# A change to a kernel

A Trainium2 kernel in raw Bass. Each change is traced through the code before it is run; then its result is given, and at the end why.

## The inputs

From the reference program:

~~~python
D_MODEL = 1024
BATCH = 1
SEQ = 512
DEPTH = 2
CHUNK = 64
Q_BLOCK = 128
D_FF = 2816
EPS = 1e-6
ROPE_BASE = 10000.0
ROPE_DIM = 32
MLA_HEADS = 8
MLA_Q_RANK = 256
MLA_KV_RANK = 128
MLA_NOPE = 64
MLA_ROPE = ROPE_DIM
MLA_V = 64
GLA_HEADS = 4
GLA_DK = 32
GLA_DV = 64
GLA_GATE_RANK = 16
GLA_TAU = 16.0
RET_HEADS = 4
RET_DK = ROPE_DIM
RET_DV = 64
MLA_WIDTH = MLA_HEADS * MLA_V
GLA_WIDTH = GLA_HEADS * GLA_DV
RET_WIDTH = RET_HEADS * RET_DV
MIX_WIDTH = MLA_WIDTH + GLA_WIDTH + RET_WIDTH
IN_SPLITS = (
    MLA_Q_RANK, MLA_KV_RANK, MLA_ROPE,
    GLA_HEADS * GLA_DK, GLA_HEADS * GLA_DK, GLA_WIDTH,
    GLA_GATE_RANK, GLA_WIDTH,
    RET_HEADS * RET_DK, RET_HEADS * RET_DK, RET_WIDTH,
    RET_WIDTH,
)
D_IN = sum(IN_SPLITS)
kernel_name = "hybrid_mla_gla_retention_macaron"
_drawn_inputs = setup_inputs
def setup_inputs(seed: int = 0) -> dict:
    key = jax.random.key(seed)
    ks = jax.random.split(key, 24)
    f32 = jnp.float32
    nrm = lambda k, shape, fan_in: jax.random.normal(k, shape, f32) * (fan_in ** -0.5)
    gain = lambda k, n: 1.0 + 0.02 * jax.random.normal(k, (DEPTH, n), f32)
    x = jax.random.normal(ks[0], (BATCH, SEQ, D_MODEL), f32)
    offset = jax.random.randint(ks[1], (BATCH, 1), 0, SEQ, dtype=jnp.int32)
    positions = offset + jnp.arange(SEQ, dtype=jnp.int32)[None, :]
    return {
        "x": x,
        "positions": positions,
        "ffn1_pre_g": gain(ks[2], D_MODEL),
        "ffn1_post_g": gain(ks[3], D_MODEL),
        "ffn1_w_gate": nrm(ks[4], (DEPTH, D_MODEL, D_FF), D_MODEL),
        "ffn1_w_up": nrm(ks[5], (DEPTH, D_MODEL, D_FF), D_MODEL),
        "ffn1_w_down": nrm(ks[6], (DEPTH, D_FF, D_MODEL), D_FF),
        "mix_pre_g": gain(ks[7], D_MODEL),
        "mix_post_g": gain(ks[8], D_MODEL),
        "w_in": nrm(ks[9], (DEPTH, D_MODEL, D_IN), D_MODEL),
        "mla_q_norm_g": gain(ks[10], MLA_Q_RANK),
        "mla_w_q_up": nrm(ks[11], (DEPTH, MLA_Q_RANK, MLA_HEADS * (MLA_NOPE + MLA_ROPE)), MLA_Q_RANK),
        "mla_kv_norm_g": gain(ks[12], MLA_KV_RANK),
        "mla_w_kv_up": nrm(ks[13], (DEPTH, MLA_KV_RANK, MLA_HEADS * (MLA_NOPE + MLA_V)), MLA_KV_RANK),
        "gla_w_gate_up": nrm(ks[14], (DEPTH, GLA_GATE_RANK, GLA_HEADS * GLA_DK), GLA_GATE_RANK),
        "gla_b_gate": 0.1 * jax.random.normal(ks[15], (DEPTH, GLA_HEADS * GLA_DK), f32),
        "gla_norm_g": gain(ks[16], GLA_DV),
        "ret_norm_g": gain(ks[17], RET_DV),
        "w_out": nrm(ks[18], (DEPTH, MIX_WIDTH, D_MODEL), MIX_WIDTH),
        "ffn2_pre_g": gain(ks[19], D_MODEL),
        "ffn2_post_g": gain(ks[20], D_MODEL),
        "ffn2_w_gate": nrm(ks[21], (DEPTH, D_MODEL, D_FF), D_MODEL),
        "ffn2_w_up": nrm(ks[22], (DEPTH, D_MODEL, D_FF), D_MODEL),
        "ffn2_w_down": nrm(ks[23], (DEPTH, D_FF, D_MODEL), D_FF),
    }
def setup_inputs(seed=0):
    import zlib
    import numpy as np
    out = dict(_drawn_inputs(seed))
    spreads = {}
    factors = {'mla_q_norm_g': 8.0,
     'mla_kv_norm_g': 7.035,
     'gla_norm_g': 14.664,
     'ret_norm_g': 15.744,
     'ffn2_pre_g': 3.818,
     'ffn2_post_g': 5.538}
    for name, (base, spread) in spreads.items():
        noise = np.random.default_rng([zlib.crc32(name.encode()), seed]).standard_normal(out[name].shape)
        drawn = base * np.exp(spread * noise) if base else spread * noise
        out[name] = __import__('jax').numpy.asarray(drawn.astype(out[name].dtype))
    for name, factor in factors.items():
        out[name] = (out[name] * factor).astype(out[name].dtype)
    return out
~~~

## The kernel

This version passes the check below. Parts that the changes do not touch are left out, as marked.

~~~python
from contextlib import ExitStack
import concourse.bass as bass
from concourse import mybir
ALU = mybir.AluOpType
ACT = mybir.ActivationFunctionType
F32 = mybir.dt.float32
F32R = mybir.dt.float32r
I32 = mybir.dt.int32
AX_X = mybir.AxisListType.X
P = 128
SEQ = 512
D = 1024
DT = D // P
DEPTH = 2
FF = 2816
FT = FF // P
CHUNK = 64
NCHUNK = SEQ // CHUNK
BLK = SEQ // P
EPS = 1e-6
TAU = 16.0
HEADS = 8
NOPE, ROPE, DV = 64, 32, 64
QK = NOPE + ROPE
QR, KVR = 256, 128
GH, DK = 4, 32
GV = GH * DV
GATE_RANK = 16
MASKED = -3.0e38
FFN_PAIRS = FT + FT // 2
IN_PAIRS, OUT_PAIRS = 8, 4
MIX_PAIRS = IN_PAIRS + OUT_PAIRS
PAIRS = 2 * FFN_PAIRS + MIX_PAIRS
SLAB = 8 * P
SQUARES = 2 * DT - 1
NORMS = 8
G_PRE = (0, 16, 32)
G_POST = (8, 24, 40)
G_Q, G_KV, G_GLA, G_RET = 48, 50, 51, 52
GAINS = 53
C_ID = 0
C_TRI = C_ID + P
C_ROT = C_TRI + P
C_DEC = C_ROT + P
C_LOW = C_DEC + GH * P
C_QDEC = C_LOW + CHUNK
C_KDEC = C_QDEC + CHUNK
C_CDEC = C_KDEC + CHUNK
C_SIGN = C_CDEC + 1
C_TWICE = C_SIGN + 1
C_HSEL = C_TWICE + 64
C_INV = C_HSEL + 2
CONSTS = C_INV + 1
X_ORDER = [0, 1, 2, 3, 4, 5, 6, 7]
F_ORDER = [4, 5, 6, 7, 0, 1, 2, 3]
TWO_PI = 6.283185307179586
C1 = 6.28125
C2 = 0.0019350051879882812
C3 = TWO_PI - C1 - C2
ROUND = 12582912.0
QK_BANK, LIN_BANKS, OUT_BANK = 0, (1, 6), 7
RING = (2, 3, 4, 5)
STEPS = HEADS * BLK
AHEAD = 3
LIN_STEP = 3
NORM_STEP = LIN_STEP + 3 * BLK
GATE_STEP = NORM_STEP + 5
DVE_STEPS = 123
ACT_STEPS = 2
def hybrid_trunk(nc, x_in, positions, stream, gains_in, w_q_up, w_kv_up, w_gate_up, b_gate, consts, out):
    ctx = ExitStack()
    with ctx:
        def sb(name, shape, dt=F32, stack=ctx):
            return stack.enter_context(nc.sbuf_tensor(name, shape, dt))
        per_layer, ahead = {}, {}
        def sem(name, times, before=0):
            made = ctx.enter_context(nc.semaphore(name))
            per_layer[made], ahead[made] = times, before
            return made
        def counter(layer):
            def due(semaphore, n):
                return layer * per_layer[semaphore] + n + ahead[semaphore]
            return due
        ps = ctx.enter_context(nc.psum_tensor("ps", [P, 8, 512], F32))
# ... lines 85 to 91 left out
        xH = sb("xH", [P, DT, SEQ], F32R)
        xL = sb("xL", [P, DT, SEQ], F32R)
        raw = sb("raw", [P, 2, 2 * SLAB])
        WH = sb("WH", [P, 2, 2 * SLAB], F32R)
        WL = sb("WL", [P, 2, 2 * SLAB], F32R)
        rstd_x = sb("rstd_x", [P, SEQ])
        f_last = sb("f_last", [P, SEQ])
        gate3 = sb("gate3", [P, SEQ])
        gate = sb("gate", [P, SEQ])
        up = sb("up", [P, SEQ])
        xg = [gate, up]
        sq = sb("sq", [P, 2, SEQ])
        acc = sb("acc", [P, SEQ])
        ident = sb("ident", [P, P])
        ones = sb("ones", [P, 1])
# ... lines 107 to 118 left out
        share = sb("share", [P, 4])
# ... lines 120 to 122 left out
        mq = sb("mq", [P, 2, SEQ])
        ckv = sb("ckv", [P, SEQ])
        krgg = sb("krgg", [P, SEQ])
        heads = sb("heads", [P, 4, SEQ])
        gq, gk, rq, rk = (heads[:, t, :] for t in range(4))
        v_tok = sb("v_tok", [P, BLK, 2 * GV])
        gates = [gate, up, f_last, gate3]
        cos = sb("cos", [P, SEQ])
        sin = sb("sin", [P, SEQ])
        wq = sb("wq", [P, 2, HEADS * P])
        wkv = sb("wkv", [P, HEADS * (NOPE + DV)])
        wgu = sb("wgu", [P, GH * DK])
        bias = sb("bias", [P, GH * DK])
# ... lines 136 to 163 left out
        wH_ready = sem("wH_ready", PAIRS)
        wL_ready = sem("wL_ready", PAIRS)
        pair_done = sem("pair_done", PAIRS, 2)
# ... lines 167 to 170 left out
        x_ready = sem("x_ready", 3 * DT, DT)
        gains_ready = sem("gains_ready", 1, 1)
        first_gains_ready = sem("first_gains_ready", 1, 1)
        xH_ready = sem("xH_ready", 3 * DT)
        xL0_ready = sem("xL0_ready", 3)
        xL_ready = sem("xL_ready", 3 * (DT - 1))
        sq_ready = sem("sq_ready", 6 * DT)
        sq_used = sem("sq_used", 3 * SQUARES)
        f_last_kept = sem("f_last_kept", 3)
        f_ready = sem("f_ready", 3 * (DT - 1))
        f_normed = sem("f_normed", 3 * DT)
        col_ready = sem("col_ready", NORMS)
        mean_ready = sem("mean_ready", NORMS)
        rstd_ready = sem("rstd_ready", NORMS)
        spread_ready = sem("spread_ready", NORMS)
        o_spread = sem("o_spread", 3)
        spread_kept = sem("spread_kept", 3)
# ... lines 188 to 192 left out
        dve_step = sem("dve_step", DVE_STEPS)
# ... lines 194 to 234 left out
        gatedL_ready = sem("gatedL_ready", 4)
        headsH_ready = sem("headsH_ready", HEADS // 2)
        headsL_ready = sem("headsL_ready", HEADS // 2)
# ... lines 238 to 255 left out
        def _(sp):
            sp.dma_start(raw[:, 0, :], stream[0]).then_inc(landed[0], 16)
            sp.dma_start(gains_all[:], gains_in.rearrange("l p g -> p l g")).then_inc(gains_landed, 16)
            for c in range(4):
                sp.dma_start(x[:, 2 * c:2 * c + 2, :], x_in[:, 2 * c:2 * c + 2, :]).then_inc(x_landed[c], 16)
            sp.dma_start(raw[:, 1, :], stream[1]).then_inc(landed[1], 16)
            sp.dma_start(ident[:], consts[:, C_ID:C_ID + P]).then_inc(ident_landed, 16)
            for c in range(4):
                sp.wait_ge(x_landed[c], 16)
                sp.sem_inc(x_ready, 2)
            with sp.Fori(1, DEPTH * PAIRS // 2) as m:
                for slot in range(2):
                    sp.wait_ge(wH_ready, 2 * m + (slot - 1))
                    sp.wait_ge(wL_ready, 2 * m + (slot - 1))
                    sp.dma_start(raw[:, slot, :], stream[2 * m + slot]).then_inc(landed[slot], 16)
            sp.wait_ge(wH_ready, DEPTH * PAIRS - 1)
            sp.wait_ge(wL_ready, DEPTH * PAIRS - 1)
            sp.dma_start(raw[:, 0, :], stream[0]).then_inc(landed[0], 16)
            for n, k in enumerate(X_ORDER):
                sp.wait_ge(x_ready, ahead[x_ready] + DEPTH * per_layer[x_ready] - DT + n + 1)
                sp.dma_start(out[:, k, :], x[:, k, :]).then_inc(out_stored, 16)
            sp.wait_ge(out_stored, 16 * DT)
        @block.tensor
        def _(pe):
            mm = nc.tensor.matmul
            pe.sem_inc(pair_done, 2)
            pe.wait_ge(start_ready, 1)
            pe.wait_ge(ident_landed, 16)
            def three(dst, wh, wl, xh, xl, start, stop):
                mm(dst, wh, xh, start=start, stop=False)
                mm(dst, wh, xl, start=False, stop=False)
                return mm(dst, wl, xh, start=False, stop=stop)
            with pe.Fori(0, DEPTH) as layer:
                due = counter(layer)
                def first_pair(p, slot, banks, stage):
                    pe.wait_ge(wH_ready, due(wH_ready, p + 1))
                    pe.wait_ge(wL_ready, due(wL_ready, p + 1))
                    for n, k in enumerate(X_ORDER):
                        pe.wait_ge(xH_ready, due(xH_ready, DT * stage + n + 1))
                        for j in range(2):
                            at = j * SLAB + k * P
                            mm(ps[:, banks[j], :], WH[:, slot, at:at + P], xH[:, k, :], start=n == 0, stop=False)
                            mm(ps[:, banks[j], :], WL[:, slot, at:at + P], xH[:, k, :], start=False, stop=False)
                        if n == 0:
                            pe.wait_ge(xL0_ready, due(xL0_ready, stage + 1))
                        else:
                            pe.wait_ge(xL_ready, due(xL_ready, (DT - 1) * stage + n))
                        for j in range(2):
                            at = j * SLAB + k * P
                            last = mm(ps[:, banks[j], :], WH[:, slot, at:at + P], xL[:, k, :],
                                      start=False, stop=n == DT - 1)
                    last.then_inc(pair_done, 1)
                def tiles_pair(p, slot, banks, widths=(P, P), spread_norm=None):
                    pe.wait_ge(wH_ready, due(wH_ready, p + 1))
                    pe.wait_ge(wL_ready, due(wL_ready, p + 1))
                    for n, k in enumerate(X_ORDER):
                        if n == DT // 2 and spread_norm is not None:
                            spread(spread_norm, 6)
                        for j in range(2):
                            at = j * SLAB + k * P
                            last = three(ps[0:widths[j], banks[j], :], WH[:, slot, at:at + widths[j]],
                                         WL[:, slot, at:at + widths[j]], xH[:, k, :], xL[:, k, :],
                                         n == 0, n == DT - 1)
                    last.then_inc(pair_done, 1)
                def columns(bank, squares):
                    pe.wait_ge(sq_used, due(sq_used, squares))
                    for c in range(BLK):
                        last = mm(ps[:, bank, c:c + 1], acc[:, c * P:(c + 1) * P], ones[:], start=True, stop=True)
                    last.then_inc(col_ready, 1)
                def spread(norm, bank):
                    pe.wait_ge(rstd_ready, due(rstd_ready, norm + 1))
                    for c in range(BLK):
                        last = mm(ps[:, bank, c * P:(c + 1) * P], rstd[:, c:c + 1].broadcast_to([P, P]), ident[:],
                                  start=True, stop=True)
                    last.then_inc(spread_ready, 1)
                def down_pair(p, slot, moving, first, last_pair, scaled=None):
                    pe.wait_ge(wH_ready, due(wH_ready, p + 1))
                    pe.wait_ge(wL_ready, due(wL_ready, p + 1))
                    for d in F_ORDER:
                        if scaled is not None and d == 0:
                            pe.wait_ge(gu_scaled, due(gu_scaled, scaled))
                        for j in range(2):
                            at = j * SLAB + d * P
                            h, l = moving[j]
                            last = three(ps[:, d, :], WH[:, slot, at:at + P], WL[:, slot, at:at + P], h, l,
                                         first and j == 0, last_pair and j == 1)
                        if last_pair and d != F_ORDER[-1]:
                            last.then_inc(f_ready, 1)
                    last.then_inc(pair_done, 1)
                def ffn(stage, f_stage, base, norm):
                    slot = base % 2
                    first_pair(base, slot, (0, 7), stage)
                    tiles_pair(base + 1, 1 - slot, (2, 3))
                    columns(6, SQUARES * stage + DT)
                    tiles_pair(base + 2, slot, (4, 5), spread_norm=norm)
                    with pe.Fori(1, FT // 2 - 1) as i:
                        for j in range(2):
                            pe.wait_ge(gu_scaled, due(gu_scaled, FT * f_stage + 2 * i + j))
                            tiles_pair(base + 2 * i + 1 + j, (slot + 1 + j) % 2, (2 * j, 2 * j + 1))
                    pe.wait_ge(gu_scaled, due(gu_scaled, FT * (f_stage + 1) - 2))
                    tiles_pair(base + FT - 1, 1 - slot, (0, 1))
                    pe.wait_ge(spread_kept, due(spread_kept, stage + 1))
                    def hidden(j, f):
                        pe.wait_ge(hH_ready, due(hH_ready, FT * f_stage + f + 2))
                        pe.wait_ge(hL_ready, due(hL_ready, FT * f_stage + f + 2))
                        return [(hH[:, f + a, :], hL[:, f + a, :]) for a in range(2)]
                    for j in range(2):
                        down_pair(base + FT + j, (slot + j) % 2, hidden(j, 2 * j), j == 0, False,
                                  scaled=FT * (f_stage + 1) if j == 0 else None)
                    with pe.Fori(1, FT // 4) as m:
                        for j in range(2):
                            down_pair(base + FT + 2 * m + j, (slot + j) % 2, hidden(j, 4 * m + 2 * j), False, False)
                    down_pair(base + FT + FT // 2 - 1, slot, hidden(0, FT - 2), False, True)
                    after(stage, norm + 1)
                def after(stage, norm):
                    pe.wait_ge(f_last_kept, due(f_last_kept, stage + 1))
                    pe.wait_ge(sq_used, due(sq_used, SQUARES * (stage + 1)))
                    for c in range(BLK):
                        mm(ps[:, 7, c:c + 1], acc[:, c * P:(c + 1) * P], ones[:], start=c == 0, stop=False,
                           skip_group_check=True)
                    pe.wait_ge(sq_ready, due(sq_ready, 2 * DT * (stage + 1)))
                    for c in range(BLK):
                        last = mm(ps[:, 7, c:c + 1], sq[:, 1, c * P:(c + 1) * P], ones[:], start=False, stop=True,
                                  skip_group_check=True)
                    last.then_inc(col_ready, 1)
                    spread(norm, 7)
                def mixer(base, norm):
                    stage = 1
                    slot = base % 2
                    def pair(i, banks, **kw):
                        tiles_pair(base + i, (slot + i) % 2, banks, **kw)
                    def values_pair(i, banks):
                        s = (slot + i) % 2
                        pe.wait_ge(wH_ready, due(wH_ready, base + i + 1))
                        pe.wait_ge(wL_ready, due(wL_ready, base + i + 1))
                        for b in range(BLK):
                            dst = ps[:, banks[b // 2], (b % 2) * GV:(b % 2 + 1) * GV]
                            for k in range(DT):
                                at, tok = k * GV, slice(b * P, (b + 1) * P)
                                mm(dst, xH[:, k, tok], WH[:, s, at:at + GV], start=k == 0, stop=False)
                                mm(dst, xH[:, k, tok], WL[:, s, at:at + GV], start=False, stop=False)
                                last = mm(dst, xL[:, k, tok], WH[:, s, at:at + GV], start=False, stop=k == DT - 1)
                        last.then_inc(pair_done, 1)
                    first_pair(base, slot, (0, 7), stage)
                    pair(1, (2, 3), widths=(P, QK + GATE_RANK))
                    columns(6, SQUARES * stage + DT)
                    pair(2, (4, 5), spread_norm=norm)
                    pe.wait_ge(in_kept, due(in_kept, 2))
                    pair(3, (0, 1))
                    pe.wait_ge(in_kept, due(in_kept, 4))
# ... lines 406 to 450 left out
                    def make_values(b):
                        mm(ps[:, RING[b], :], ckv[:, b * P:(b + 1) * P],
                           wkv[:].rearrange("p (h c) -> p h c", h=HEADS)[:, :, NOPE:NOPE + DV],
                           start=True, stop=True).then_inc(vm_psum, 1)
# ... lines 455 to 510 left out
                    def linear_squares(t):
                        pe.wait_ge(o_sq, due(o_sq, t + 1))
                        for c in range(BLK):
                            last = mm(ps[:, LIN_BANKS[0], t * 8 + 2 * c:t * 8 + 2 * c + 2], sq[:, t % 2, c * P:(c + 1) * P],
                                      head_sel, start=True, stop=True)
                        last.then_inc(o_sq_used if t < 3 else col_ready, 1)
                    def linear_spread(t):
                        if t == 0:
# ... lines 519 to 521 left out
                        for c in range(BLK):
                            for h in range(2):
                                at = t * 8 + 2 * c + h
                                last = mm(ps[h * DV:(h + 1) * DV, LIN_BANKS[t % 2], c * P:(c + 1) * P],
                                          rstd[:, at:at + 1].broadcast_to([P, DV]), ident[:], start=True, stop=True)
                        last.then_inc(o_spread if t < 3 else spread_ready, 1)
                    def linear(n):
                        if n < LIN_STEP:
                            state_parts(n + 1)
                        elif n < NORM_STEP:
                            b = (n - LIN_STEP) // 3
                            (gated_scores, retention_scores, linear_values)[(n - LIN_STEP) % 3](b)
                        elif NORM_STEP < n <= NORM_STEP + 2:
                            for t in range(2):
                                linear_squares(2 * (n - NORM_STEP - 1) + t)
                        elif GATE_STEP <= n < GATE_STEP + 4:
                            linear_spread(n - GATE_STEP)
                    def scores(m):
                        h, b = divmod(m, BLK)
                        if b == 0:
                            pe.wait_ge(q_ready, due(q_ready, h + 1))
                            pe.wait_ge(k_kept, due(k_kept, h + 1))
                        if m < BLK:
                            pe.wait_ge(vm_kept, due(vm_kept, m + 1))
                        mm(ps[:, RING[m % 4], 0:(b + 1) * P], qT[:, h % 2, b * P:(b + 1) * P],
                           kT[:, h % 2, 0:(b + 1) * P], start=True, stop=True).then_inc(scored, 1)
# ... lines 548 to 553 left out
                    def values(m):
                        h, b = divmod(m, BLK)
                        pe.wait_ge(turn_kept, due(turn_kept, m + 1))
                        if b == 0 and h % 2 == 0 and h:
                            pe.wait_ge(headsL_ready, due(headsL_ready, h // 2))
                        rows = slice(DV * (h % 2), DV * (h % 2 + 1))
                        for kk in range(b + 1):
                            last = mm(ps[rows, OUT_BANK, b * P:(b + 1) * P], v_mla[:, kk, h * DV:(h + 1) * DV],
                                      probT[:, m % 2, kk * P:(kk + 1) * P], start=kk == 0, stop=kk == b)
                        last.then_inc(valued, 1)
                    pe.wait_ge(in_kept, due(in_kept, 12))
                    for b in range(BLK):
                        make_values(b)
                    make_q(0)
                    pe.wait_ge(kpe_ready, due(kpe_ready, 1))
                    mm(ps[NOPE:P, LIN_BANKS[0], :], twice[NOPE:QK, :], krgg[NOPE:QK, :], start=True,
                       stop=True).then_inc(kpe_psum, 1)
# ... lines 571 to 584 left out
                            make_q(h + 2)
                        if h + 2 < HEADS and b == 2:
                            make_k(h + 2)
                        linear(n)
                        if n + AHEAD < STEPS:
                            scores(n + AHEAD)
                    values(STEPS - 1)
                    pe.wait_ge(gatedL_ready, due(gatedL_ready, 4))
                    pe.wait_ge(headsL_ready, due(headsL_ready, HEADS // 2))
                    for i in range(OUT_PAIRS):
                        down_pair(base + IN_PAIRS + i, (slot + i) % 2,
                                  [(xH[:, 2 * i + a, :], xL[:, 2 * i + a, :]) for a in range(2)],
                                  i == 0, i == OUT_PAIRS - 1)
                    after(stage, norm + 3)
                ffn(0, 0, 0, 0)
                mixer(FFN_PAIRS, 2)
                ffn(2, 1, FFN_PAIRS + MIX_PAIRS, 6)
        @block.scalar
        def _(act):
            af = nc.scalar.activation
            steps = [0]
            act.wait_ge(landed[0], 16)
            af(WH[:, 0, :], raw[:, 0, :], ACT.Copy).then_inc(wH_ready, 1)
            with act.Fori(0, DEPTH) as layer:
                due = counter(layer)
                steps[0] = 0
                def link(instruction):
                    steps[0] += 1
                    instruction.then_inc(act_step, 1)
                    act.wait_ge(act_step, due(act_step, steps[0]))
                def high(p, m, slot):
                    act.wait_ge(landed[slot], due(landed[slot], 16 * (m + 1)))
                    act.wait_ge(pair_done, due(pair_done, p - 1))
                    af(WH[:, slot, :], raw[:, slot, :], ACT.Copy).then_inc(wH_ready, 1)
                def high_at(p):
                    high(p, p // 2, p % 2)
                def split_x(stage, p):
                    for n, k in enumerate(X_ORDER):
                        act.wait_ge(x_ready, due(x_ready, DT * stage + n + 1 - DT))
                        g = first_gains[:, k:k + 1] if stage == 0 else gains[:, G_PRE[stage] + k:G_PRE[stage] + k + 1]
                        last = af(xH[:, k, :], x[:, k, :], ACT.Copy, scale=g)
# ... lines 626 to 631 left out
                    for n, k in enumerate(X_ORDER):
                        square(n, SQUARES * stage, x[:, k, :])
                def square(n, used, src):
                    if n >= 2:
                        act.wait_ge(sq_used, due(sq_used, used + n - 1))
                    af(sq[:, n % 2, :], src, ACT.Square).then_inc(sq_ready, 1)
                def keep_spread(stage, norm):
                    act.wait_ge(spread_ready, due(spread_ready, norm + 1))
                    af(rstd_x[:], ps[:, 6, :], ACT.Copy).then_inc(spread_kept, 1)
                def hidden(n, f):
                    act.wait_ge(gu_scaled, due(gu_scaled, n + 1))
                    af(gate[:], gate[:], ACT.Silu).then_inc(silu_ready, 1)
                    act.wait_ge(h_ready, due(h_ready, n + 1))
                    af(hH[:, f, :], up[:], ACT.Copy).then_inc(hH_ready, 1)
                def after(stage, p):
                    for n, d in enumerate(F_ORDER):
                        if n < DT - 1:
                            act.wait_ge(f_ready, due(f_ready, (DT - 1) * stage + n + 1))
                        else:
                            act.wait_ge(pair_done, due(pair_done, p + 1))
                        square(n, SQUARES * stage + DT, ps[:, d, :])
                def ffn(stage, f_stage, base, norm):
                    n0 = FT * f_stage
                    if stage == 0:
                        act.wait_ge(first_gains_ready, due(first_gains_ready, 0))
                    split_x(stage, base + 1)
                    high_at(base + 2)
                    high_at(base + 3)
                    keep_spread(stage, norm)
                    hidden(n0, 0)
                    hidden(n0 + 1, 1)
                    high_at(base + 4)
                    hidden(n0 + 2, 2)
                    with act.Fori(1, FT // 2 - 1) as i:
                        for j in range(2):
                            f = 2 * i + 1 + j
                            high(base + 2 + f, (base + 3 + j) // 2 + i, (base + 3 + j) % 2)
                            hidden(n0 + f, f)
                    high_at(base + FT + 1)
                    hidden(n0 + FT - 1, FT - 1)
                    with act.Fori(1, FT // 4) as m:
                        for j in range(2):
                            high(base + FT + 2 * m + j, (base + FT + j) // 2 + m, (base + FT + j) % 2)
                    high_at(base + FT + FT // 2 - 1)
                    high_at(base + FT + FT // 2)
                    after(stage, base + FFN_PAIRS - 1)
# ... lines 678 to 736 left out
                    def keep_k(h):
                        act.wait_ge(k_psum, due(k_psum, h + 1))
                        af(kT[0:NOPE, h % 2, :], ps[0:NOPE, QK_BANK, :], ACT.Copy).then_inc(k_kept, 1)
# ... lines 740 to 753 left out
                    def keep_heads(i):
                        act.wait_ge(valued, due(valued, 2 * BLK * (i + 1)))
                        af(xH[:, i, :], ps[:, OUT_BANK, :], ACT.Copy).then_inc(headsH_ready, 1)
# ... lines 757 to 818 left out
        def _(dve):
# ... lines 820 to 822 left out
            nc.vector.memset(ones_row[:], 1.0)
            nc.vector.memset(minus_half[:], -0.5).then_inc(start_ready, 1)
            dve.wait_ge(gains_landed, 16)
            nc.vector.tensor_copy(first_gains[:], gains_all[:, 0, G_PRE[0]:G_PRE[0] + DT]).then_inc(first_gains_ready, 1)
            nc.vector.tensor_copy(gains[:], gains_all[:, 0, :]).then_inc(gains_ready, 1)
            dve.wait_ge(wH_ready, 1)
            tt(WL[:, 0, :], raw[:, 0, :], WH[:, 0, :].bitcast(F32), ALU.subtract).then_inc(wL_ready, 1)
            dve.wait_ge(first_gains_ready, 1)
            dve.wait_ge(gains_ready, 1)
            with dve.Fori(0, DEPTH) as layer:
                due = counter(layer)
                steps[0] = 0
                def link(instruction):
                    steps[0] += 1
                    instruction.then_inc(dve_step, 1)
                    dve.wait_ge(dve_step, due(dve_step, steps[0]))
                def lows(p, slot):
                    dve.wait_ge(wH_ready, due(wH_ready, p + 1))
                    tt(WL[:, slot, :], raw[:, slot, :], WH[:, slot, :].bitcast(F32), ALU.subtract).then_inc(wL_ready, 1)
                def low_at(p):
                    lows(p, p % 2)
                def add_square(n, ready, used):
                    dve.wait_ge(sq_ready, due(sq_ready, ready + n + 1))
                    if n:
                        dve.wait_ge(sq_used, due(sq_used, used + n))
                        tt(acc[:], acc[:], sq[:, n % 2, :], ALU.add).then_inc(sq_used, 1)
                    else:
                        nc.vector.tensor_copy(acc[:], sq[:, 0, :]).then_inc(sq_used, 1)
                def mean_of(norm, bank, scale, eps):
                    dve.wait_ge(col_ready, due(col_ready, norm + 1))
                    ts(mean[:, 0:BLK], ps[:, bank, 0:BLK], scale, eps, ALU.mult, ALU.add).then_inc(mean_ready, 1)
                def low_first(stage):
                    dve.wait_ge(xH_ready, due(xH_ready, DT * stage + 1))
                    g = first_gains[:, 0:1] if stage == 0 else gains[:, G_PRE[stage]:G_PRE[stage] + 1]
                    stt(xL[:, 0, :], x[:, 0, :], g, xH[:, 0, :].bitcast(F32), ALU.mult,
                        ALU.subtract).then_inc(xL0_ready, 1)
                def hidden(n, f, banks, first=False):
                    if not first:
                        dve.wait_ge(hL_ready, due(hL_ready, n))
                    for j, dst in enumerate((gate, up)):
                        last = tt(dst[:], ps[:, banks[j], :], rstd_x[:], ALU.mult)
                    last.then_inc(gu_scaled, 1)
                    dve.wait_ge(silu_ready, due(silu_ready, n + 1))
                    tt(up[:], gate[:], up[:], ALU.mult).then_inc(h_ready, 1)
                    dve.wait_ge(hH_ready, due(hH_ready, n + 1))
                    tt(hL[:, f, :], up[:], hH[:, f, :].bitcast(F32), ALU.subtract).then_inc(hL_ready, 1)
                def after(stage, norm, share):
                    for n in range(DT - 1):
                        add_square(n, 2 * DT * stage + DT, SQUARES * stage + DT)
                        if F_ORDER[n] == 7:
                            nc.vector.tensor_copy(f_last[:], ps[:, 7, :]).then_inc(f_last_kept, 1)
                    mean_of(norm, 7, 1.0 / (D * share * share), EPS / (share * share))
                    dve.wait_ge(spread_ready, due(spread_ready, norm + 1))
                    link(nc.vector.tensor_copy(gate3[:], ps[:, 7, :]))
                    normed = (acc, sq[:, 0, :])
                    def to_residual(n):
                        k = X_ORDER[n]
                        g = G_POST[stage] + k
                        dve.wait_ge(f_normed, due(f_normed, DT * stage + n + 1))
                        stt(x[:, k, :], normed[n % 2][:], gains[:, g:g + 1], x[:, k, :], ALU.mult,
                            ALU.add).then_inc(x_ready, 1)
                    for n, k in enumerate(X_ORDER):
                        src = f_last[:] if k == 7 else ps[:, k, :]
                        if n >= 2:
                            dve.wait_ge(x_ready, due(x_ready, DT * stage + n - 1))
                        tt(normed[n % 2][:], src, gate3[:], ALU.mult).then_inc(f_normed, 1)
                        if n >= 1:
                            to_residual(n - 1)
                        if n == 2 and stage < 2:
                            low_first(stage + 1)
                    to_residual(DT - 1)
                    dve.wait_ge(x_ready, due(x_ready, DT * (stage + 1)))
                def ffn(stage, f_stage, base, norm):
                    n0 = FT * f_stage
                    if stage == 0:
                        low_first(0)
                    low_at(base + 1)
                    for n in range(DT):
                        add_square(n, 2 * DT * stage, SQUARES * stage)
                    low_at(base + 2)
                    mean_of(norm, 6, 1.0 / D, EPS)
                    low_at(base + 3)
                    dve.wait_ge(spread_kept, due(spread_kept, stage + 1))
                    hidden(n0, 0, (0, 7), first=True)
                    hidden(n0 + 1, 1, (2, 3))
                    low_at(base + 4)
                    dve.wait_ge(pair_done, due(pair_done, base + 3))
                    hidden(n0 + 2, 2, (4, 5))
                    with dve.Fori(1, FT // 2 - 1) as i:
                        for j in range(2):
                            f = 2 * i + 1 + j
                            lows(base + 2 + f, (base + 3 + j) % 2)
                            dve.wait_ge(pair_done, due(pair_done, base + f + 1))
                            hidden(n0 + f, f, (2 * j, 2 * j + 1))
                    dve.wait_ge(pair_done, due(pair_done, base + FT))
                    hidden(n0 + FT - 1, FT - 1, (0, 1))
                    low_at(base + FT + 1)
                    with dve.Fori(1, FT // 4) as m:
                        for j in range(2):
                            lows(base + FT + 2 * m + j, (base + FT + j) % 2)
                    low_at(base + FT + FT // 2 - 1)
                    low_at(base + FT + FT // 2)
                    after(stage, norm + 1, 0.5)
                def mixer(base, norm):
# ... lines 927 to 931 left out
                    low_at(base + 3)
                    def keep(bank, dst, r0=0, r1=P):
                        tt(dst[r0:r1], ps[r0:r1, bank, :], rstd_x[r0:r1, :], ALU.mult).then_inc(in_kept, 1)
                    dve.wait_ge(spread_kept, due(spread_kept, 2))
                    nc.vector.tensor_copy(rx_col[:], rstd[:, 0:BLK])
                    dve.wait_ge(pair_done, due(pair_done, base + 1))
                    keep(0, mq[:, 0, :])
                    keep(7, mq[:, 1, :])
                    dve.wait_ge(pair_done, due(pair_done, base + 2))
                    keep(2, ckv)
                    keep(3, krgg, NOPE, QK + GATE_RANK)
                    dve.wait_ge(mix_landed, due(mix_landed, 16 * 7))
                    link(nc.vector.tensor_copy(sin[:], cos[:].bitcast(I32)))
                    link(ts(sin[:], sin[:], inv_freq, None, ALU.mult))
# ... lines 946 to 949 left out
                    ts(sin[:], sin[:], 3.1415925, -3.1415925, ALU.min, ALU.max).then_inc(angle_ready, 1)
                    dve.wait_ge(pair_done, due(pair_done, base + 3))
                    keep(4, gq)
                    keep(5, gk)
# ... lines 954 to 956 left out
                    ts(cos[:], cos[:], -2.0, 1.0, ALU.mult, ALU.add).then_inc(rope_ready, 1)
                    dve.wait_ge(pair_done, due(pair_done, base + 4))
                    keep(0, rq)
                    keep(1, rk)
                    low_at(base + 5)
                    dve.wait_ge(col_ready, due(col_ready, norm + 2))
                    ts(mean[:, 0:BLK], ps[:, 6, 0:BLK], 1.0 / QR, EPS, ALU.mult, ALU.add)
                    ts(mean[:, BLK:2 * BLK], ps[:, 6, BLK:2 * BLK], 1.0 / KVR, EPS, ALU.mult, ALU.add).then_inc(mean_ready, 1)
                    dve.wait_ge(z_ready, due(z_ready, 1))
                    dve.wait_ge(soft_ready, due(soft_ready, 1))
                    stt(zg[:], ps[:, 7, :], 0.0, kf[:], ALU.min, ALU.subtract).then_inc(log_ready, 1)
                    low_at(base + 6)
                    dve.wait_ge(cum_ready, due(cum_ready, 1))
                    nc.vector.tensor_copy(b_last[:], ps[:, 7, CHUNK - 1::CHUNK]).then_inc(b_last_ready, 1)
                    low_at(base + 7)
                    dve.wait_ge(spread_ready, due(spread_ready, norm + 2))
# ... lines 973 to 976 left out
                    dve.wait_ge(exp_ready, due(exp_ready, 3))
                    tt(kf[:], gk[:], enb[:], ALU.mult).then_inc(k_ready, 1)
                    tt(kb[:], gk[:], eb[:], ALU.mult).then_inc(k_ready, 1)
                    tt(zg[:], zg[:], gk[:], ALU.mult).then_inc(k_ready, 1)
                    def turn(i, t, bank, r0, r1):
                        dve.wait_ge(rot_ready, due(rot_ready, i + 1))
# ... lines 983 to 985 left out
                        return tt(t[r0:r1, :], t[r0:r1, :], tmp, ALU.add)
                    dve.wait_ge(pair_done, due(pair_done, base + 7))
                    keep(0, gates[0])
                    keep(1, gates[1])
# ... lines 990 to 1062 left out
                    def linear(n):
                        if 1 <= n < LIN_STEP:
                            queries(n - 1)
                        if n < LIN_STEP:
                            add_states(n + 1)
                        elif n < NORM_STEP:
                            b, part = divmod(n - LIN_STEP, 3)
                            if part == 0:
                                if 2 <= b + 1 < BLK and b >= 1:
                                    queries(b + 1)
                                keep_low(b)
                            elif part == 1:
                                decayed(b)
                        elif n == NORM_STEP + 2:
                            dve.wait_ge(col_ready, due(col_ready, norm + 3))
                            ts(mean[:], ps[:, LIN_BANKS[0], 0:32], 1.0 / DV, EPS, ALU.mult, ALU.add).then_inc(mean_ready, 1)
                            low_at(base + IN_PAIRS)
                        if GATE_STEP <= n < GATE_STEP + 4:
                            gated_output(n - GATE_STEP)
                        if GATE_STEP + 2 <= n < GATE_STEP + 6:
                            t = n - GATE_STEP - 2
                            dve.wait_ge(gatedH_ready, due(gatedH_ready, t + 1))
                            tt(xL[:, 4 + t, :], heads[:, t, :], xH[:, 4 + t, :].bitcast(F32), ALU.subtract).then_inc(gatedL_ready, 1)
                        if n == GATE_STEP + 6:
                            low_at(base + IN_PAIRS + 1)
# ... lines 1088 to 1182 left out
    def tiles(w):
        return w.reshape(DT, P, w.shape[1]).transpose(1, 0, 2).reshape(P, -1)
    def rows(w):
        return w.reshape(-1, 2, P, D).transpose(0, 2, 1, 3).reshape(-1, P, 2 * SLAB)
    blocks = []
    for l in range(DEPTH):
        def ffn(name):
            wg, wu, wd = (inputs[f"{name}_w_{k}"][l] for k in ("gate", "up", "down"))
            for f in range(FT):
                c = slice(f * P, (f + 1) * P)
                blocks.append(np.concatenate([tiles(wg[:, c]), tiles(wu[:, c])], 1)[None])
            blocks.append(rows(wd))
        ffn("ffn1")
        w = inputs["w_in"][l]
        at = np.cumsum([0, 256, 128, 32, 128, 128, 256, 16, 256, 128, 128, 256, 256])
        mq, mkv, mkr, gq, gk, gv, gg, gr, rq, rk, rv, rg = (int(a) for a in at[:-1])
# ... lines 1199 to 1248 left out
def kernel(**inputs):
# ... lines 1250 to 1254 left out
    args = {k: nc.dram_tensor(k, v.shape, mybir.dt.from_np(v.dtype), kind="ExternalInput").ap()
            for k, v in arrays.items()}
    out = nc.dram_tensor("out", (P, DT, SEQ), F32, kind="ExternalOutput").ap()
# ... lines 1258 to 1262 left out
~~~

## The check

Each version is built for the chip and then run in the instruction-level simulator with its race detector on. The run must end, and the outputs must be finite and agree with the reference within bounds. A version can fail by a data race, a semaphore race, a deadlock, NaN or inf, wrong values, a read of memory that it has not written, or a refusal by the build. The simulator fills memory that was never written with NaN and refuses most reads of bytes that still belong to an earlier tile.

## Change 1, to the kernel above

~~~diff
--- before.py
+++ after.py
@@ -52,7 +52,9 @@
 C_INV = C_HSEL + 2
 CONSTS = C_INV + 1
 X_ORDER = [0, 1, 2, 3, 4, 5, 6, 7]
-F_ORDER = [4, 5, 6, 7, 0, 1, 2, 3]
+F_ORDER = [0, 1, 2, 3, 4, 5, 6, 7]
+FFN_START = [4, 5, 6, 7, 0, 1, 2, 3]
+MIX_START, MIX_REST = [0, 1, 6], [2, 3, 4, 5, 7]
 TWO_PI = 6.283185307179586
 C1 = 6.28125
 C2 = 0.0019350051879882812
@@ -65,7 +67,7 @@
 LIN_STEP = 3
 NORM_STEP = LIN_STEP + 3 * BLK
 GATE_STEP = NORM_STEP + 5
-DVE_STEPS = 123
+DVE_STEPS = 120
 ACT_STEPS = 2
 def hybrid_trunk(nc, x_in, positions, stream, gains_in, w_q_up, w_kv_up, w_gate_up, b_gate, consts, out):
     ctx = ExitStack()
@@ -95,7 +97,7 @@
         WH = sb("WH", [P, 2, 2 * SLAB], F32R)
         WL = sb("WL", [P, 2, 2 * SLAB], F32R)
         rstd_x = sb("rstd_x", [P, SEQ])
-        f_last = sb("f_last", [P, SEQ])
+        f_first = sb("f_first", [P, SEQ])
         gate3 = sb("gate3", [P, SEQ])
         gate = sb("gate", [P, SEQ])
         up = sb("up", [P, SEQ])
@@ -126,7 +128,7 @@
         heads = sb("heads", [P, 4, SEQ])
         gq, gk, rq, rk = (heads[:, t, :] for t in range(4))
         v_tok = sb("v_tok", [P, BLK, 2 * GV])
-        gates = [gate, up, f_last, gate3]
+        gates = [gate, up, f_first, gate3]
         cos = sb("cos", [P, SEQ])
         sin = sb("sin", [P, SEQ])
         wq = sb("wq", [P, 2, HEADS * P])
@@ -176,9 +178,10 @@
         xL_ready = sem("xL_ready", 3 * (DT - 1))
         sq_ready = sem("sq_ready", 6 * DT)
         sq_used = sem("sq_used", 3 * SQUARES)
-        f_last_kept = sem("f_last_kept", 3)
+        f_first_kept = sem("f_first_kept", 3)
         f_ready = sem("f_ready", 3 * (DT - 1))
-        f_normed = sem("f_normed", 3 * DT)
+        f_normed = sem("f_normed", 3 * DT, DT)
+        rstd_kept = sem("rstd_kept", 3, 1)
         col_ready = sem("col_ready", NORMS)
         mean_ready = sem("mean_ready", NORMS)
         rstd_ready = sem("rstd_ready", NORMS)
@@ -279,6 +282,8 @@
         def _(pe):
             mm = nc.tensor.matmul
             pe.sem_inc(pair_done, 2)
+            pe.sem_inc(rstd_kept, 1)
+            pe.sem_inc(f_normed, DT)
             pe.wait_ge(start_ready, 1)
             pe.wait_ge(ident_landed, 16)
             def three(dst, wh, wl, xh, xl, start, stop):
@@ -293,6 +298,10 @@
                     for n, k in enumerate(X_ORDER):
                         pe.wait_ge(xH_ready, due(xH_ready, DT * stage + n + 1))
                         for j in range(2):
+                            if n == 0 and j == 0:
+                                pe.wait_ge(rstd_kept, due(rstd_kept, stage))
+                            elif n == 0:
+                                pe.wait_ge(f_normed, due(f_normed, DT * (stage - 1) + 2))
                             at = j * SLAB + k * P
                             mm(ps[:, banks[j], :], WH[:, slot, at:at + P], xH[:, k, :], start=n == 0, stop=False)
                             mm(ps[:, banks[j], :], WL[:, slot, at:at + P], xH[:, k, :], start=False, stop=False)
@@ -328,23 +337,26 @@
                         last = mm(ps[:, bank, c * P:(c + 1) * P], rstd[:, c:c + 1].broadcast_to([P, P]), ident[:],
                                   start=True, stop=True)
                     last.then_inc(spread_ready, 1)
-                def down_pair(p, slot, moving, first, last_pair, scaled=None):
+                def down_tile(p, slot, d, moving, first, last_pair):
+                    for j in range(2):
+                        at = j * SLAB + d * P
+                        h, l = moving[j]
+                        last = three(ps[:, d, :], WH[:, slot, at:at + P], WL[:, slot, at:at + P], h, l,
+                                     first and j == 0, last_pair and j == 1)
+                    if last_pair and d != F_ORDER[-1]:
+                        last.then_inc(f_ready, 1)
+                    return last
+                def down_pair(p, slot, moving, first, last_pair, order=F_ORDER, scaled=None):
                     pe.wait_ge(wH_ready, due(wH_ready, p + 1))
                     pe.wait_ge(wL_ready, due(wL_ready, p + 1))
-                    for d in F_ORDER:
+                    for d in order:
                         if scaled is not None and d == 0:
                             pe.wait_ge(gu_scaled, due(gu_scaled, scaled))
-                        for j in range(2):
-                            at = j * SLAB + d * P
-                            h, l = moving[j]
-                            last = three(ps[:, d, :], WH[:, slot, at:at + P], WL[:, slot, at:at + P], h, l,
-                                         first and j == 0, last_pair and j == 1)
-                        if last_pair and d != F_ORDER[-1]:
-                            last.then_inc(f_ready, 1)
+                        last = down_tile(p, slot, d, moving, first, last_pair)
                     last.then_inc(pair_done, 1)
                 def ffn(stage, f_stage, base, norm):
                     slot = base % 2
-                    first_pair(base, slot, (0, 7), stage)
+                    first_pair(base, slot, (0, 1), stage)
                     tiles_pair(base + 1, 1 - slot, (2, 3))
                     columns(6, SQUARES * stage + DT)
                     tiles_pair(base + 2, slot, (4, 5), spread_norm=norm)
@@ -361,6 +373,7 @@
                         return [(hH[:, f + a, :], hL[:, f + a, :]) for a in range(2)]
                     for j in range(2):
                         down_pair(base + FT + j, (slot + j) % 2, hidden(j, 2 * j), j == 0, False,
+                                  order=FFN_START if j == 0 else F_ORDER,
                                   scaled=FT * (f_stage + 1) if j == 0 else None)
                     with pe.Fori(1, FT // 4) as m:
                         for j in range(2):
@@ -368,17 +381,17 @@
                     down_pair(base + FT + FT // 2 - 1, slot, hidden(0, FT - 2), False, True)
                     after(stage, norm + 1)
                 def after(stage, norm):
-                    pe.wait_ge(f_last_kept, due(f_last_kept, stage + 1))
+                    pe.wait_ge(f_first_kept, due(f_first_kept, stage + 1))
                     pe.wait_ge(sq_used, due(sq_used, SQUARES * (stage + 1)))
                     for c in range(BLK):
-                        mm(ps[:, 7, c:c + 1], acc[:, c * P:(c + 1) * P], ones[:], start=c == 0, stop=False,
+                        mm(ps[:, 0, c:c + 1], acc[:, c * P:(c + 1) * P], ones[:], start=c == 0, stop=False,
                            skip_group_check=True)
                     pe.wait_ge(sq_ready, due(sq_ready, 2 * DT * (stage + 1)))
                     for c in range(BLK):
-                        last = mm(ps[:, 7, c:c + 1], sq[:, 1, c * P:(c + 1) * P], ones[:], start=False, stop=True,
+                        last = mm(ps[:, 0, c:c + 1], sq[:, 1, c * P:(c + 1) * P], ones[:], start=False, stop=True,
                                   skip_group_check=True)
                     last.then_inc(col_ready, 1)
-                    spread(norm, 7)
+                    spread(norm, 0)
                 def mixer(base, norm):
                     stage = 1
                     slot = base % 2
@@ -396,7 +409,7 @@
                                 mm(dst, xH[:, k, tok], WL[:, s, at:at + GV], start=False, stop=False)
                                 last = mm(dst, xL[:, k, tok], WH[:, s, at:at + GV], start=False, stop=k == DT - 1)
                         last.then_inc(pair_done, 1)
-                    first_pair(base, slot, (0, 7), stage)
+                    first_pair(base, slot, (0, 1), stage)
                     pair(1, (2, 3), widths=(P, QK + GATE_RANK))
                     columns(6, SQUARES * stage + DT)
                     pair(2, (4, 5), spread_norm=norm)
@@ -561,6 +574,8 @@
                             last = mm(ps[rows, OUT_BANK, b * P:(b + 1) * P], v_mla[:, kk, h * DV:(h + 1) * DV],
                                       probT[:, m % 2, kk * P:(kk + 1) * P], start=kk == 0, stop=kk == b)
                         last.then_inc(valued, 1)
+                    def mixed(i):
+                        return [(xH[:, 2 * i + a, :], xL[:, 2 * i + a, :]) for a in range(2)]
                     pe.wait_ge(in_kept, due(in_kept, 12))
                     for b in range(BLK):
                         make_values(b)
@@ -588,13 +603,21 @@
                         linear(n)
                         if n + AHEAD < STEPS:
                             scores(n + AHEAD)
+                        else:
+                            if n + AHEAD == STEPS:
+                                pe.wait_ge(gatedL_ready, due(gatedL_ready, 4))
+                                pe.wait_ge(headsL_ready, due(headsL_ready, 1))
+                                pe.wait_ge(wH_ready, due(wH_ready, base + IN_PAIRS + 1))
+                                pe.wait_ge(wL_ready, due(wL_ready, base + IN_PAIRS + 1))
+                            down_tile(base + IN_PAIRS, slot, MIX_START[n + AHEAD - STEPS], mixed(0), True, False)
                     values(STEPS - 1)
-                    pe.wait_ge(gatedL_ready, due(gatedL_ready, 4))
-                    pe.wait_ge(headsL_ready, due(headsL_ready, HEADS // 2))
-                    for i in range(OUT_PAIRS):
-                        down_pair(base + IN_PAIRS + i, (slot + i) % 2,
-                                  [(xH[:, 2 * i + a, :], xL[:, 2 * i + a, :]) for a in range(2)],
-                                  i == 0, i == OUT_PAIRS - 1)
+                    for d in MIX_REST:
+                        if d == OUT_BANK:
+                            pe.wait_ge(headsL_ready, due(headsL_ready, HEADS // 2))
+                        last = down_tile(base + IN_PAIRS, slot, d, mixed(0), True, False)
+                    last.then_inc(pair_done, 1)
+                    for i in range(1, OUT_PAIRS):
+                        down_pair(base + IN_PAIRS + i, (slot + i) % 2, mixed(i), False, i == OUT_PAIRS - 1)
                     after(stage, norm + 3)
                 ffn(0, 0, 0, 0)
                 mixer(FFN_PAIRS, 2)
@@ -869,27 +892,33 @@
                 def after(stage, norm, share):
                     for n in range(DT - 1):
                         add_square(n, 2 * DT * stage + DT, SQUARES * stage + DT)
-                        if F_ORDER[n] == 7:
-                            nc.vector.tensor_copy(f_last[:], ps[:, 7, :]).then_inc(f_last_kept, 1)
-                    mean_of(norm, 7, 1.0 / (D * share * share), EPS / (share * share))
+                        if n == 0:
+                            nc.vector.tensor_copy(f_first[:], ps[:, 0, :]).then_inc(f_first_kept, 1)
+                    mean_of(norm, 0, 1.0 / (D * share * share), EPS / (share * share))
                     dve.wait_ge(spread_ready, due(spread_ready, norm + 1))
-                    link(nc.vector.tensor_copy(gate3[:], ps[:, 7, :]))
                     normed = (acc, sq[:, 0, :])
+                    def norm_tile(n):
+                        k = X_ORDER[n]
+                        a, b = (f_first[:], ps[:, 0, :]) if k == 0 else (ps[:, k, :], gate3[:])
+                        if n >= 2:
+                            dve.wait_ge(x_ready, due(x_ready, DT * stage + n - 1))
+                        tt(normed[n % 2][:], a, b, ALU.mult).then_inc(f_normed, 1)
                     def to_residual(n):
                         k = X_ORDER[n]
                         g = G_POST[stage] + k
                         dve.wait_ge(f_normed, due(f_normed, DT * stage + n + 1))
                         stt(x[:, k, :], normed[n % 2][:], gains[:, g:g + 1], x[:, k, :], ALU.mult,
                             ALU.add).then_inc(x_ready, 1)
-                    for n, k in enumerate(X_ORDER):
-                        src = f_last[:] if k == 7 else ps[:, k, :]
+                    norm_tile(0)
+                    to_residual(0)
+                    nc.vector.tensor_copy(gate3[:], ps[:, 0, :]).then_inc(rstd_kept, 1)
+                    dve.wait_ge(rstd_kept, due(rstd_kept, stage + 1))
+                    for n in range(1, DT):
+                        norm_tile(n)
+                        if n == 1 and stage < 2:
+                            low_first(stage + 1)
                         if n >= 2:
-                            dve.wait_ge(x_ready, due(x_ready, DT * stage + n - 1))
-                        tt(normed[n % 2][:], src, gate3[:], ALU.mult).then_inc(f_normed, 1)
-                        if n >= 1:
                             to_residual(n - 1)
-                        if n == 2 and stage < 2:
-                            low_first(stage + 1)
                     to_residual(DT - 1)
                     dve.wait_ge(x_ready, due(x_ready, DT * (stage + 1)))
                 def ffn(stage, f_stage, base, norm):
@@ -903,7 +932,7 @@
                     mean_of(norm, 6, 1.0 / D, EPS)
                     low_at(base + 3)
                     dve.wait_ge(spread_kept, due(spread_kept, stage + 1))
-                    hidden(n0, 0, (0, 7), first=True)
+                    hidden(n0, 0, (0, 1), first=True)
                     hidden(n0 + 1, 1, (2, 3))
                     low_at(base + 4)
                     dve.wait_ge(pair_done, due(pair_done, base + 3))
@@ -936,7 +965,7 @@
                     nc.vector.tensor_copy(rx_col[:], rstd[:, 0:BLK])
                     dve.wait_ge(pair_done, due(pair_done, base + 1))
                     keep(0, mq[:, 0, :])
-                    keep(7, mq[:, 1, :])
+                    keep(1, mq[:, 1, :])
                     dve.wait_ge(pair_done, due(pair_done, base + 2))
                     keep(2, ckv)
                     keep(3, krgg, NOPE, QK + GATE_RANK)
~~~

### Trace

1. Hunks in order.
 - Constants: `F_ORDER` becomes 0..7. `FFN_START`, `MIX_START = [0, 1, 6]` and `MIX_REST = [2, 3, 4, 5, 7]` are new. `DVE_STEPS` goes from 123 to 120.
 - `f_last` becomes `f_first`, same shape, also as `gates[2]`.
 - Semaphores: `f_first_kept`, `f_normed` with 8 ahead, and new `rstd_kept` (3 per layer, 1 ahead). PE pre-increments both.
 - `first_pair`: two new waits; banks (0, 7) become (0, 1).
 - `down_tile` is split from `down_pair`, with an `order` argument.
 - PE `after`: columns and spread move from bank 7 to bank 0.
 - Mixer: three tiles of the first output pair are issued at the last attention steps, the rest after `values(STEPS - 1)`.
 - DVE `after`: reordered; tile 0 reads its spread from PSUM.
 - `hidden` and `keep` read bank 1 instead of 7.

2. Does the step count agree? The removed line is `link(nc.vector.tensor_copy(gate3[:], ps[:, 7, :]))`, traced once in each of three `after` calls. 123 - 3 = 120. Closed.

3. Counts of `rstd_kept`. Layer 0 stage 0: PE waits 0+0+1 = 1, its own increment. Stage 1 waits 2, met by the stage 0 copy. Layer 1 stage 0 waits 3+0+1 = 4, which is 1 plus the three copies of layer 0. DVE's own wait is `stage + 1`, value 2 at stage 0. All are exact.

4. Counts of `f_normed`. PE waits `DT * (stage - 1) + 2`: layer 0 stage 0 gives -6+8 = 2, below its own 8. Stage 1 gives 10, i.e. `norm_tile(1)` of stage 0. Layer 1 stage 0 gives 24-6+8 = 26; after layer 0 stage 2's second tile the total is 8+16+2 = 26. DVE waits 9 before `to_residual(0)`, which needs PE's 8 and its own 1, so no other mixture meets it. PE's increment precedes its matmuls, on which every DVE norm depends.

5. Does `first_pair` overwrite PSUM still being read? Bank 0's last readers are `norm_tile(0)` and the `gate3` copy, both DVE; the latter increments `rstd_kept`, and the former was already waited for by `to_residual(0)`. Bank 1's reader is `norm_tile(1)`, covered by the second wait. ACT's squares of both banks precede `sq_ready` 16, which PE waited for in `after`. Banks 2 and 3 are written by the next pair, after the eighth `xH_ready`, hence after the eighth `x_ready` and every norm. DVE may read banks 2..7 while PE writes 0 and 1; the Trainium skill's PSUM page puts collisions at bank and quadrant, so separate banks are clean.

6. DVE `after`, start. n=0: `add_square` waits for ACT's square of bank 0, then `f_first` is copied from it. PE writes columns to bank 0 only after `f_first_kept` and `sq_used` 15 (8+7 per stage). Only c=0 starts; the bits of the whole bank are cleared and the other columns overwrite, as the PSUM page describes. The second sweep accumulates. `mean_of(norm, 0, ...)` reads after `col_ready`; the spread overwrites bank 0 after `rstd_ready`, downstream of that read. Closed.

7. Same-engine hazards in the reordered tail. The VectorE page says DRAIN does not make a read-after-write safe. `norm_tile(0)` reads `f_first`: its completion was waited for by PE and comes back through `spread_ready`. Operands are one SBUF and one PSUM, legal. `to_residual(0)` waits `f_normed`. `gate3` is copied, then `rstd_kept` is waited for before `norm_tile(1)`. n=2: `norm_tile(2)` rewrites `acc` after one new `x_ready` (residual 0). n=3 needs two, and residual 1 was issued at n=2. n=7 needs six; residual 5 was issued at n=6. After the loop residual 7 is issued. No self-deadlock.

8. `low_first(stage + 1)` at n=1 waits for ACT's `xH` tile 0, which needs one `x_ready`; residual 0 is already issued. ACT has finished square 7, since PE used it. The `xL[:, 0, :]` readers on PE finished before `spread_ready`, as matmuls complete in order. The partly omitted `split_x` cannot be judged; the printed loop does tile 0 first. Closed.

9. FFN banks. `hidden(n0, 0, (0, 1))` follows `spread_kept`, whose spread was issued after `first_pair`. Loop i=1, j=0 writes banks 0,1 after `gu_scaled` 2; i=5, j=0 after 10, the previous user of 0,1 being f=9 (count 10). The final pair, f=21, waits 20, covering f=19. In the first down pair, `FFN_START` puts 4..7 first: 4,5 were read by f=2, 6 by `spread_kept`, 7 is idle. The `scaled` wait of 22 precedes d=0. The second pair goes 0..7, accumulating. In the last pair seven `f_ready` come from d=0..6, and ACT walks the same `F_ORDER`, taking d=7 on `pair_done`.

10. Mixer input. `keep(0)` and `keep(1)` give `in_kept` 2, and `pair(3, (0, 1))` waits for 2. Bank 7's last reader was stage 0's norm of tile 7, done before `first_pair` ended. Parts of the projections that use bank 7 are left out; leaving 7 empty removes an occupant.

11. Early output tiles: n=29, 30, 31 give indices 0, 1, 2, banks 0, 1, 6. Is `headsL_ready` 1 enough, when `mixed(0)` reads tiles 0 and 1 and `keep_heads(i)` writes `xH[:, i, :]`? Alone it is not: tile 1 needs 2. But `values(24)` (h=6, b=0) already waited `headsL_ready` 3 on PE, before step 29 given that only `values(31)` remains after the loop. Covered.

12. Are those banks free? Bank 0: `scores(28)`, issued at n=25, waited `q_ready` 8 and `k_kept` 8. Banks 1 and 6: the last spreads are at n=22 and 23. `gatedL_ready` 4 follows `heads[:, 3, :]` from `gated_output(3)`; that body is left out, but its result is consumed by the printed subtraction. Squares in bank 1 were read at n=17. `linear(29..31)` does nothing.

13. Deadlock at n=29? `gatedL_ready` 4 comes at DVE step 25, `low_at(base + IN_PAIRS)` at step 17. All scores up to 31 were issued by n=28. `high` for pair base+10 still waits for pair base+8, which needs head pair 3; the same increment ends `MIX_REST`.

14. Banks 2..5 follow `values(31)`, which waited `turn_kept` 32, so every probability turn was kept. Bank 7 waits `headsL_ready` 4, after the low parts read it. Later pairs read tiles 2..7 after that wait. Pair 1 uses start False on all eight banks, each started once. Reuse of `f_first` and `gate3` follows the gates' consumption by `gatedL_ready`.

15. Weighing: no fault found. The riskiest access is the bank 0 write in `first_pair` against the spread read there, closed by `pe.wait_ge(rstd_kept, due(rstd_kept, stage))`; next is `xH[:, 1, :]` at step 29, closed by the wait in `values(24)`. The residual risk lies in the omitted mixer code. The forecast is a pass.

Verdict before the run: it passes the check (chance of passing: 86 in 100).

### Result

The version passed the check.

## Why change 1 passed

A near version failed with a data race:

~~~text
PsumBankConflict: PSUM bank conflict (core 0): PE WRITE(ps) and the earlier DVE READ(ps) both use PSUM bank 0, partitions 0-31, and nothing orders them: the earlier instruction is DVE instruction #149 and engine PE is only synchronized with DVE instructions through #148.
Prior Instruction I-4749 : DVE TensorCopy out=[dt.float32@gate3_set:[[512, 128], [1, 512]]] in=[dt.float32@ps_set:[[4096, 128], [1, 512]]]  update:S[dve_step]++1
[cut]
~~~

From that version to this one:

~~~diff
--- before.py
+++ after.py
@@ -68,5 +68,5 @@
 NORM_STEP = LIN_STEP + 3 * BLK
 GATE_STEP = NORM_STEP + 5
-DVE_STEPS = 123
+DVE_STEPS = 120
 ACT_STEPS = 2
 def hybrid_trunk(nc, x_in, positions, stream, gains_in, w_q_up, w_kv_up, w_gate_up, b_gate, consts, out):
@@ -181,5 +181,6 @@
         f_first_kept = sem("f_first_kept", 3)
         f_ready = sem("f_ready", 3 * (DT - 1))
-        f_normed = sem("f_normed", 3 * DT)
+        f_normed = sem("f_normed", 3 * DT, DT)
+        rstd_kept = sem("rstd_kept", 3, 1)
         col_ready = sem("col_ready", NORMS)
         mean_ready = sem("mean_ready", NORMS)
@@ -282,4 +283,6 @@
             mm = nc.tensor.matmul
             pe.sem_inc(pair_done, 2)
+            pe.sem_inc(rstd_kept, 1)
+            pe.sem_inc(f_normed, DT)
             pe.wait_ge(start_ready, 1)
             pe.wait_ge(ident_landed, 16)
@@ -296,4 +299,8 @@
                         pe.wait_ge(xH_ready, due(xH_ready, DT * stage + n + 1))
                         for j in range(2):
+                            if n == 0 and j == 0:
+                                pe.wait_ge(rstd_kept, due(rstd_kept, stage))
+                            elif n == 0:
+                                pe.wait_ge(f_normed, due(f_normed, DT * (stage - 1) + 2))
                             at = j * SLAB + k * P
                             mm(ps[:, banks[j], :], WH[:, slot, at:at + P], xH[:, k, :], start=n == 0, stop=False)
@@ -905,5 +912,6 @@
                     norm_tile(0)
                     to_residual(0)
-                    link(nc.vector.tensor_copy(gate3[:], ps[:, 0, :]))
+                    nc.vector.tensor_copy(gate3[:], ps[:, 0, :]).then_inc(rstd_kept, 1)
+                    dve.wait_ge(rstd_kept, due(rstd_kept, stage + 1))
                     for n in range(1, DT):
                         norm_tile(n)
~~~

The place most likely to break was PSUM bank 0 at the boundary between stages. In the new DVE `after`, `to_residual(0)` raises `x_ready` before `nc.vector.tensor_copy(gate3[:], ps[:, 0, :])`. ACT can therefore write tile 0 of `xH`, and PE can begin `first_pair` in bank 0, while the copy still reads the spread there.

The near version had only `link(...)` on that copy, and `dve_step` is waited for by DVE itself. Its message names this copy as the prior instruction, DVE #149, with PE synchronized only through #148; #148 is likely the first residual update, which the message does not name.

This version puts `.then_inc(rstd_kept, 1)` on the copy, and PE waits `due(rstd_kept, stage)` before its first bank 0 matmul. Values are 1, 2, 3 in layer 0 and 4 at the start of layer 1, each met exactly. Bank 1, read by `norm_tile(1)`, is guarded by `due(f_normed, DT * (stage - 1) + 2)`: 2, 10, 18, then 26. An unguarded bank 1 alone was not run.

The deciding rule is that engines touching one bank and quadrant must be ordered. It comes from the message and agrees with the Trainium skill's PSUM page. That the order holds on a chip follows from these waits and was not run there.

The trace in hindsight. The forecast was right. Step 5 decided it, with the counts of steps 3 and 4: it names the `gate3` copy as a last reader of bank 0 and closes it with `rstd_kept`, the pair that the near version's message reports. Steps 8, 10, 12 and 14 leaned in part on left-out code: `split_x`, the projections that use bank 7, `gated_output`, the code that raises `q_ready` and the low parts of the heads. Step 11 also assumed where the loop calls `values`. The pass settles these doubts for the simulator's check only.

To carry over. When a reordering lets the first tile's ready signal go out before the last read of a PSUM bank that the next stage overwrites, check that the overwriting engine waits for that read, or for a signal that follows its completion, and that a step semaphore waited for only by its own engine is not taken as cover.
